# A change to a kernel

A Trainium2 kernel in Tile for eight cores. Each change is traced through the code before it is run; then its result is given, and at the end why.

## The inputs

From the reference program:

~~~python
D_MODEL = 2048
BATCH = 1
SEQ = 512
DEPTH = 1
CHUNK = 64
N_META = 16
QB = 128
N_BUCKETS = 32
MAX_DISTANCE = 128
A_HEADS = 8
A_HEAD_DIM = 128
KV_RANK = 256
IDX_HEADS = 16
IDX_DIM = 64
TOPK_MAX = 256
B_HEADS = 8
B_QK_DIM = 64
B_V_DIM = 128
A_WIDTH = A_HEADS * A_HEAD_DIM
B_WIDTH = B_HEADS * B_V_DIM
IN_SIZES = (A_WIDTH, KV_RANK, A_WIDTH, IDX_HEADS * IDX_DIM, IDX_DIM, IDX_HEADS,
            2 * B_HEADS * B_QK_DIM, 2 * B_HEADS * B_QK_DIM, B_WIDTH, B_WIDTH,
            D_MODEL, D_MODEL)
IN_WIDTH = (3 * A_WIDTH + KV_RANK + IDX_HEADS * IDX_DIM + IDX_DIM + IDX_HEADS
            - A_WIDTH + 4 * B_HEADS * B_QK_DIM + 2 * B_WIDTH + 2 * D_MODEL)
EPS = 1e-6
kernel_name = "chunk_causal_dsa_diffattn_gated_hybrid"
_drawn_inputs = setup_float32
def setup_float32(seed: int = 0) -> dict:
    key = jax.random.key(0)
    ks = jax.random.split(key, 18)
    f32 = jnp.float32
    nrm = lambda k, shape, s: jax.random.normal(k, shape, f32) * s
    L = DEPTH
    return {
        "x": nrm(ks[0], (BATCH, SEQ, D_MODEL), 1.0),
        "meta_tokens": nrm(ks[1], (N_META, D_MODEL), 1.0),
        "rel_bias": nrm(ks[2], (N_BUCKETS, A_HEADS + B_HEADS), 0.5),
        "pre_norm_w": 1.0 + nrm(ks[3], (L, D_MODEL), 0.02),
        "w_in": nrm(ks[4], (L, D_MODEL, IN_WIDTH), D_MODEL ** -0.5),
        "kv_norm_w": 1.0 + nrm(ks[5], (L, KV_RANK), 0.02),
        "w_uk": nrm(ks[6], (L, KV_RANK, A_HEADS, A_HEAD_DIM), KV_RANK ** -0.5),
        "w_uv": nrm(ks[7], (L, KV_RANK, A_HEADS, A_HEAD_DIM), KV_RANK ** -0.5),
        "idx_k_norm_w": 1.0 + nrm(ks[8], (L, IDX_DIM), 0.02),
        "idx_k_norm_b": nrm(ks[9], (L, IDX_DIM), 0.02),
        "diff_lambda": nrm(ks[10], (L, 4, B_QK_DIM), 0.1),
        "diff_subln_w": 1.0 + nrm(ks[11], (L, B_V_DIM), 0.02),
        "w_o_a": nrm(ks[12], (L, A_WIDTH, D_MODEL), A_WIDTH ** -0.5),
        "w_o_b": nrm(ks[13], (L, B_WIDTH, D_MODEL), B_WIDTH ** -0.5),
        "w_out": nrm(ks[14], (L, D_MODEL, D_MODEL), D_MODEL ** -0.5),
        "post_norm_w": 1.0 + nrm(ks[15], (L, D_MODEL), 0.02),
    }
def setup_float32(seed=0):
    import zlib
    import numpy as np
    out = dict(_drawn_inputs(seed))
    spreads = {}
    factors = {'kv_norm_w': 8.0,
     'idx_k_norm_w': 4.185,
     'idx_k_norm_b': 4.735,
     'diff_subln_w': 3.893,
     'post_norm_w': 3.881}
    for name, (base, spread) in spreads.items():
        noise = np.random.default_rng([zlib.crc32(name.encode()), seed]).standard_normal(out[name].shape)
        drawn = base * np.exp(spread * noise) if base else spread * noise
        out[name] = __import__('jax').numpy.asarray(drawn.astype(out[name].dtype))
    for name, factor in factors.items():
        out[name] = (out[name] * factor).astype(out[name].dtype)
    return out
def setup_inputs():
    return {k: jnp.asarray(v).astype(jnp.bfloat16) for k, v in setup_float32(0).items()}
~~~

## The kernel

This version passes the check below.

~~~python
import math
import numpy as np
import ml_dtypes
import concourse.bass as bass
from concourse import mybir
BF = mybir.dt.bfloat16
F16 = mybir.dt.float16
F32 = mybir.dt.float32
ACT = mybir.ActivationFunctionType
OP = mybir.AluOpType
GROUP = [list(range(8))]
EPS = 1e-6
NEG = -1e30
T = 528
MAX8 = (("core_a", "core_b", "hbm"))
def input_shard_spec():
    return {
        "x": (None, MAX8, None),
        "w_uk": (None, None, MAX8, None),
        "w_uv": (None, None, MAX8, None),
        "w_o_a": (None, None, MAX8),
        "w_o_b": (None, None, MAX8),
        "w_out": (None, None, MAX8),
        "post_norm_w": (None, MAX8),
    }
def _onehot():
    rel = np.arange(-527, 129)
    n = np.abs(rel)
    large = 8 + np.floor(np.log(np.maximum(n, 1) / 8.0) / math.log(16.0) * 8 + 1e-9).astype(int)
    b = np.where(rel > 0, 16, 0) + np.where(n < 8, n, np.minimum(large, 15))
    oh = np.zeros((32, 656), np.float32)
    oh[b, np.arange(656)] = 1.0
    return oh.astype(ml_dtypes.bfloat16)
def _rankmask():
    m = np.zeros((8, T), np.float32)
    for c in range(8):
        m[c, 80 + 64 * c:] = NEG
    return m
def kernel(tc, ins, outs):
    with tc.sbuf_pool(name="sb", bufs=1) as sb, tc.psum_pool(name="ps", bufs=1) as ps, tc.manual_schedule():
        _body(tc, ins, outs, sb, ps)
def _body(tc, ins, outs, sb, ps):
    nc = tc.nc
    x = ins["x"]
    w_in = ins["w_in"]
    ds = bass.ds
    pe, act, dve, pool = nc.tensor, nc.scalar, nc.vector, nc.gpsimd
    c_ident = nc.inline_tensor(np.eye(128, dtype=np.float32), "c_ident")
    c_onehot = nc.inline_tensor(_onehot(), "c_onehot")
    c_rmask = nc.inline_tensor(_rankmask(), "c_rmask")
    fd = nc.dram_tensor("fd", [128, 656], BF)
    fd2 = nc.dram_tensor("fd2", [128, 656], BF)
    def mm_ps(dt=F32):
        return ps.tile([128, 512 if dt == F32 else 1024], dt, tag="mm", bufs=3, name="mmps")
    def s_ps(dt=F32):
        return ps.tile([128, 1024], dt, tag="s", bufs=2, name="sps")
    def po_ps():
        return ps.tile([128, 512], F32, tag="po", bufs=1, name="pops")
    def rsq(dst, src, n, p0, p1, w=1):
        dve.tensor_scalar(dst, src, 1.0 / n, EPS, OP.mult, OP.add)
        pool.tensor_tensor(dst, dst, mhalf[p0:p1, 0:w], OP.pow)
    kto = sb.tile([128, 2, 64], F16, tag="w1", bufs=4, name="kto")
    kto2 = sb.tile([128, 2, 64], F16, name="kto2")
    own = sb.tile([80, 2048], BF, tag="w1", bufs=4, name="own")
    nc.sync.dma_start(out=own[0:64, :], in_=x[0])
    nc.sync.dma_start(out=own[64:80, :], in_=ins["meta_tokens"][:, :])
    idf = sb.tile([128, 128], F32, name="idf")
    act.dma_start(out=idf[:], in_=c_ident[:, :])
    gin = sb.tile([16, 128], BF, name="gin")
    act.dma_start(out=gin[:], in_=ins["pre_norm_w"][0].rearrange("(k p) -> k p", p=128))
    wr = w_in[0].rearrange("(k p) c -> p k c", p=128)
    w_ck = sb.tile([128, 16, 256], BF, tag="wo", bufs=1, name="w_ck")
    nc.sync.dma_start(out=w_ck[:], in_=wr[:, :, 1024:1280])
    w_iq = []
    for c in range(4):
        w = sb.tile([128, 4, 1104], BF, tag="w2", bufs=4, name="w_iq")
        nc.sync.dma_start(out=w[:], in_=wr[:, 4 * c:4 * c + 4, 2304:3408])
        w_iq.append(w)
        if c == 1:
            pid = nc.sync.partition_id()
            rbc = sb.tile([32, 2], BF, name="rbc")
            nc.sync.dma_start(out=rbc[:, 0:1], in_=ins["rel_bias"][:, ds(pid, 1)])
            nc.sync.dma_start(out=rbc[:, 1:2], in_=ins["rel_bias"][:, ds(pid + 8, 1)])
            oneh = sb.tile([32, 656], BF, name="oneh")
            nc.sync.dma_start(out=oneh[:], in_=c_onehot[:, :])
    def win_cols(base, width):
        return w_in[0, :, ds(base + pid * width, width)].rearrange("(k p) c -> p k c", p=128)
    def w1(base, nm):
        w = sb.tile([128, 16, 128], BF, tag="w1", bufs=4, name=nm)
        nc.sync.dma_start(out=w[:], in_=win_cols(base, 128))
        return w
    def w2(src, nm):
        w = sb.tile([128, 16, 256], BF, tag="w2", bufs=4, name=nm)
        nc.sync.dma_start(out=w[:], in_=src)
        return w
    w_kb = w1(4432, "w_kb")
    w_vb = sb.tile([128, 16, 128], BF, tag="w1", bufs=4, name="w_vb")
    rmask = sb.tile([64, T], F32, name="rmask")
    nc.sync.dma_start(out=rmask[:], in_=c_rmask[ds(pid, 1), :].broadcast_to([64, T]))
    scr = sb.tile([128, 8], F32, name="scr")
    dve.memset(scr[:], 0.0)
    act.activation(scr[:, 0:4], scr[:, 4:8], ACT.Exp)
    kvw = sb.tile([80, 256], BF, name="kvw")
    act.dma_start(out=kvw[:], in_=ins["kv_norm_w"][0].partition_broadcast(80))
    iknw = sb.tile([80, 64], BF, name="iknw")
    act.dma_start(out=iknw[:], in_=ins["idx_k_norm_w"][0].partition_broadcast(80))
    iknb = sb.tile([80, 64], BF, name="iknb")
    act.dma_start(out=iknb[:], in_=ins["idx_k_norm_b"][0].partition_broadcast(80))
    zeros = sb.tile([128, 512], F16, name="zeros")
    dve.memset(zeros[:], 0.0)
    onesf = sb.tile([80, 128], F32, name="onesf")
    dve.memset(onesf[:], 1.0)
    mhalf = sb.tile([128, 8], F32, name="mhalf")
    dve.memset(mhalf[:], -0.5)
    idb = sb.tile([128, 128], BF, name="idb")
    idh = sb.tile([128, 128], F16, name="idh")
    gT = sb.tile([128, 16], F32, name="gT")
    uT = sb.tile([128, 16, T], F16, tag="big", bufs=1, name="uT")
    uhl = sb.tile([128, 16, 2, 80], F16, name="uhl")
    hr64 = sb.tile([64, 8, 256], BF, name="hr64")
    KT = sb.tile([128, 4, T], F16, name="KT")
    SMr = sb.tile([64, 8, T], BF, name="SMr")
    def warm(n):
        for i in range(n):
            pe.matmul(pw_[:], zeros[:, 0:128], zeros[:], start=True, stop=True)
    with tc.collective(replica_groups=GROUP, shared_outs=[uT[:], hr64[:], KT[:], SMr[:]], sems=5) as cc:
        sem = cc.sems
        spq = s_ps()
        spk = s_ps()
        pck = spk[:, 0:512]
        pik = spk[:, 512:1024]
        pw_ = po_ps()
        for g in range(2):
            pe.matmul(spq[:, 512 * g:512 * g + 512], zeros[:, 0:128], zeros[:], start=True, stop=False, skip_group_check=True)
        warm(5)
        dve.tensor_copy(idb[:], idf[:])
        pg = mm_ps(BF)
        pe.transpose(pg[:, 0:16], gin[:], idb[0:16, 0:16])
        dve.tensor_copy(gT[:], pg[:, 0:16])
        sqj = sb.tile([80, 2048], BF, tag="t4", bufs=1, name="sqj")
        st_own = sb.tile([80, 2], F32, name="st_own")
        act.activation(sqj[:, 0:1152], own[:, 0:1152], ACT.Square, accum_out=st_own[:, 0:1])
        dve.tensor_tensor_reduce(sqj[:, 1152:2048], own[:, 1152:2048], own[:, 1152:2048], 1.0, 0.0, OP.mult, OP.add, st_own[:, 1:2])
        tmpf = sb.tile([128, 4, 320], F32, tag="t5", bufs=1, name="tmpf")
        tv = [tmpf[:, c, :].rearrange("p (k f) -> p k f", k=4) for c in range(4)]
        def t1(c):
            p = mm_ps(BF)
            for k in range(4):
                pe.transpose(p[:, 80 * k:80 * k + 80], own[:, 128 * (4 * c + k):128 * (4 * c + k) + 128], idb[0:80, 0:80])
            dve.tensor_tensor(tv[c], p[:, 0:320].rearrange("p (k f) -> p k f", k=4),
                              gT[:, 4 * c:4 * c + 4].unsqueeze(2).broadcast_to([128, 4, 80]), OP.mult)
        dve.tensor_tensor(st_own[:, 0:1], st_own[:, 0:1], st_own[:, 1:2], OP.add)
        rsq(st_own[:, 0:1], st_own[:, 0:1], 2048, 0, 80)
        t1(0)
        t1(1)
        diag = sb.tile([80, 80], F32, name="diag")
        dve.tensor_scalar(diag[:], idf[0:80, 0:80], st_own[:, 0:1], None, OP.mult)
        warm(3)
        pr = mm_ps()
        pe.matmul(pr[:, 0:80], onesf[:], diag[:], start=True, stop=True)
        t1(2)
        Rb = sb.tile([128, 80], F32, name="Rb")
        dve.tensor_copy(Rb[:], pr[:, 0:80])
        warm(2)
        def t2(c):
            dve.tensor_tensor(tv[c], tv[c], Rb[:].unsqueeze(1).broadcast_to([128, 4, 80]), OP.mult)
            act.copy(uhl[:, 4 * c:4 * c + 4, 0, :], tv[c])
        t2(0)
        t1(3)
        for c in range(1, 4):
            t2(c)
        for c in range(4):
            dve.tensor_tensor(uhl[:, 4 * c:4 * c + 4, 1, :], tv[c], uhl[:, 4 * c:4 * c + 4, 0, :], OP.subtract)
        dve.tensor_copy(idh[:], idf[:])
        act.copy(uT[:, :, 0:16], uhl[:, :, 0, 64:80])
        for h in range(2):
            inc = cc.remote_dma_broadcast_einops(uT[:, 8 * h:8 * h + 8, 16:T], uhl[:, 8 * h:8 * h + 8, 0, 0:64],
                                                 remote_sem=sem[0], repeat="R p k c -> S p k (R c)")
        cc.wait_inc(sem[0], 2 * inc, acquire=[uT[:, :, 16:T]])
        for hl in range(2):
            for k in range(16):
                pe.matmul(pck[0:80, 0:256], uhl[:, k, hl, :], w_ck[:, k, :], start=hl + k == 0, stop=hl + k == 16)
        st_c = sb.tile([80, 1], F32, name="st_c")
        jk = sb.tile([80, 256], F32, name="jk")
        act.activation(jk[:], pck[0:80, 0:256], ACT.Square, accum_out=st_c[:])
        rsq(st_c[:], st_c[:], 256, 0, 80)
        pk = sb.tile([80, 4, 128], F16, name="pk")
        dve.scalar_tensor_tensor(pk[:, 2:4, :].rearrange("p a b -> p (a b)"), pck[0:80, 0:256], st_c[:, 0:1], kvw[:], OP.mult, OP.mult)
        def send_keys(f0, i, src):
            p = mm_ps(F16)
            for f in range(2):
                pe.transpose(p[:, 80 * f:80 * f + 80], pk[:, f0 + f, :], idh[0:80, 0:80])
            pv = p[:, 0:160].rearrange("p (f c) -> p f c", f=2)
            dve.tensor_copy(src[:], pv[:, :, 0:64])
            act.copy(KT[:, f0:f0 + 2, 0:16], pv[:, :, 64:80])
            inc = cc.remote_dma_broadcast_einops(KT[:, f0:f0 + 2, 16:T], src[:], remote_sem=sem[i], repeat="R p f c -> S p f (R c)")
            cc.wait_inc(sem[i], inc, acquire=[KT[:, f0:f0 + 2, 16:T]])
        for c in range(4):
            for k in range(4):
                for hl in range(2):
                    pe.matmul(pik[0:80, 0:80], uhl[:, 4 * c + k, hl, :], w_iq[c][:, k, 1024:1104], start=c + k + hl == 0, stop=c + k + hl == 7)
            for R in range(8):
                for k in range(4):
                    pe.matmul(spq[:, 128 * R:128 * R + 128], w_iq[c][:, k, 128 * R:128 * R + 128],
                              uhl[:, 4 * c + k, :, 0:64], start=False, stop=c + k == 6, skip_group_check=True)
        iw2 = sb.tile([128, 8], F32, name="iw2")
        iwb = sb.tile([64, 8], F32, name="iwb")
        iwv = pik[0:64, 64:80].rearrange("p (j e h) -> p j e h", j=4, e=2)
        dve.tensor_copy(iw2[0:64, :].rearrange("p (j h) -> p j h", j=4), iwv[:, :, 0, :])
        mu = sb.tile([80, 2], F32, name="mu")
        ikc = sb.tile([80, 64], F32, name="ikc")
        dve.tensor_scalar(ikc[:], pik[0:80, 0:64], -1.0 / 64, None, OP.mult, OP.add, accum_out=mu[:, 0:1])
        dve.tensor_copy(iwb[:].rearrange("p (j h) -> p j h", j=4), iwv[:, :, 1, :])
        pi = mm_ps()
        pe.matmul(pi[64:128, 0:8], idf[0:64, 0:64], iwb[:], start=True, stop=True)
        dve.tensor_scalar(ikc[:], pik[0:80, 0:64], mu[:, 0:1], None, OP.add)
        act.activation(jk[:, 0:64], ikc[:], ACT.Square, accum_out=mu[:, 1:2])
        rsq(mu[:, 1:2], mu[:, 1:2], 64, 0, 80)
        dve.scalar_tensor_tensor(ikc[:], ikc[:], mu[:, 1:2], iknw[:], OP.mult, OP.mult)
        dve.tensor_tensor(ikc[:], ikc[:], iknb[:], OP.add)
        dve.tensor_copy(pk[:, 0, 0:64], ikc[:])
        dve.tensor_copy(pk[:, 0, 64:128], ikc[:])
        for e in range(2):
            dve.tensor_tensor(pk[:, 1, 64 * e:64 * e + 64], ikc[:], pk[:, 0, 0:64], OP.subtract)
        act.copy(iw2[64:128, :], pi[64:128, 0:8])
        rb2 = sb.tile([32, 2, 128], BF, name="rb2")
        dve.tensor_copy(rb2[:], rbc[:].unsqueeze(2).broadcast_to([32, 2, 128]))
        F = []
        for i, dr in ((1, fd), (0, fd2)):
            fsb = sb.tile([128, 656], BF, tag="fsb", bufs=2, name="fsb")
            for c0, c1 in ((0, 512), (512, 656)):
                pf = mm_ps()
                pe.matmul(pf[:, 0:c1 - c0], rb2[:, i, :], oneh[:, c0:c1], start=True, stop=True)
                act.copy(fsb[:, c0:c1], pf[:, 0:c1 - c0])
            nc.sync.dma_start(out=dr[:, :], in_=fsb[:])
            Ft = sb.tile([128, T], BF, name="F%d" % i)
            F.append(Ft)
        FB, FA = F
        send_keys(0, 2, kto)
        send_keys(2, 3, kto2)
        inc = cc.remote_dma_broadcast_einops(hr64[:], own[0:64, :].rearrange("p (s c) -> p s c", s=8),
                                             remote_sem=sem[1], rearrange="R p S c -> S p R c")
        cc.wait_inc(sem[1], inc, acquire=[hr64[:]])
        iqr = sb.tile([128, 8, 2, 64], F16, name="iqr")
        for g in range(2):
            pq = spq[:, 512 * g:512 * g + 512].rearrange("p (r h q) -> p r h q", r=4, h=2)
            iql = sb.tile([128, 4, 64], F32, tag="iql", bufs=2, name="iql")
            act.copy(iql[:], pq[:, :, 1, :])
            dve.tensor_tensor(iql[:], pq[:, :, 0, :], iql[:], OP.add)
            act.copy(iqr[:, 4 * g:4 * g + 4, 0, :], iql[:])
            dve.tensor_tensor(iqr[:, 4 * g:4 * g + 4, 1, :], iql[:], iqr[:, 4 * g:4 * g + 4, 0, :], OP.subtract)
        w_qb = sb.tile([128, 16, 128], BF, tag="w1", bufs=4, name="w_qb")
        w_zb = sb.tile([128, 16, 128], BF, tag="w1", bufs=4, name="w_zb")
        nc.sync.dma_start(out=w_qb[:], in_=win_cols(3408, 128))
        nc.sync.dma_start(out=w_vb[:], in_=win_cols(5456, 128))
        lp = sb.tile([128, 4, 64], BF, name="lp")
        nc.sync.dma_start(out=lp[:], in_=ins["diff_lambda"][0].partition_broadcast(128))
        slw = sb.tile([128, 128], BF, name="slw")
        nc.sync.dma_start(out=slw[:], in_=ins["diff_subln_w"][0].partition_broadcast(128))
        wuk = sb.tile([128, 2, 128], BF, name="wuk")
        nc.sync.dma_start(out=wuk[:], in_=ins["w_uk"][0, :, 0, :].rearrange("(k p) c -> p k c", p=128))
        wuv = sb.tile([128, 2, 128], BF, name="wuv")
        nc.sync.dma_start(out=wuv[:], in_=ins["w_uv"][0, :, 0, :].rearrange("(k p) c -> p k c", p=128))
        nc.sync.dma_start(out=w_zb[:], in_=win_cols(6480, 128))
        nc.sync.dma_start(out=FB[:], in_=bass.AP(tensor=fd, offset=127, ap=[[655, 128], [1, T]]))
        nc.sync.dma_start(out=FA[:], in_=bass.AP(tensor=fd2, offset=127, ap=[[655, 128], [1, T]]))
        w_gb = w2(win_cols(9552, 256), "w_gb")
        w_qa = w1(0, "w_qa")
        w_ga = w2(win_cols(7504, 256), "w_ga")
        w_za = w1(1280, "w_za")
        w_o = sb.tile([128, 16, 256], BF, tag="w2", bufs=4, name="w_o")
        nc.sync.dma_start(out=w_o[:, 0:8, :], in_=ins["w_o_b"][0].rearrange("(k p) c -> p k c", p=128))
        nc.sync.dma_start(out=w_o[:, 8:16, :], in_=ins["w_o_a"][0].rearrange("(k p) c -> p k c", p=128))
        w_ou = w2(ins["w_out"][0].rearrange("(k p) c -> p k c", p=128), "w_ou")
        pw = sb.tile([128, 256], BF, name="pw")
        nc.sync.dma_start(out=pw[:], in_=ins["post_norm_w"][0].partition_broadcast(128))
        hres = sb.tile([128, 4, 256], BF, name="hres")
        for e in range(2):
            nc.sync.dma_start(out=hres[64 * e:64 * e + 64, :, :], in_=hr64[:].rearrange("p (t e) c -> p t e c", e=2)[:, :, e, :])
        qb = sb.tile([128, 512], F16, name="qb")
        kb = sb.tile([128, T], F16, name="kb")
        vb = sb.tile([128, 5, 128], F16, name="vb")
        qa = sb.tile([128, 512], F16, name="qa")
        ka = sb.tile([128, T], F16, name="ka")
        va = sb.tile([128, 5, 128], F16, name="va")
        szb = sb.tile([128, 4, 128], F16, name="szb")
        sza = sb.tile([128, 4, 128], F16, name="sza")
        sgb = sb.tile([128, 2, 512], F16, name="sgb")
        sga = sb.tile([128, 2, 512], F16, name="sga")
        def colmm(w, done):
            p = mm_ps()
            for q in range(4):
                for k in range(4 * q, 4 * q + 4):
                    pe.matmul(p[:], w[:, k, :], uT[:, k, 16:T], start=k == 0, stop=k == 15)
                if q == 3:
                    done(p)
                yield
        def tokmm(w, done):
            p = mm_ps()
            for s in range(4):
                for k in range(16):
                    pe.matmul(p[:, 128 * s:128 * s + 128], uT[:, k, 16 + 128 * s:144 + 128 * s], w[:, k, :], start=k == 0, stop=k == 15)
                if s == 3:
                    done(p)
                yield
        def scaled(dst, sc_):
            return lambda p: act.activation(dst, p[:], ACT.Copy, scale=sc_)
        def meta_mm(fn, dst, M):
            p = mm_ps()
            for k in range(16):
                fn(p, k)
            act.copy(dst, p[0:M, 0:16] if M == 128 else p[0:16, 0:128])
        def silu2(sz):
            def done(p):
                th = sb.tile([128, 512], F16, tag="th", bufs=2, name="th")
                act.activation(th[:], p[:], ACT.Tanh, scale=0.5)
                dve.scalar_tensor_tensor(sz[:].rearrange("p t d -> p (t d)"), th[:], 1.0, p[:], OP.add, OP.mult)
            return done
        def sig(g, m):
            def done(p):
                act.activation(g[:, m, :], p[:], ACT.Tanh, scale=0.5)
                dve.tensor_scalar(g[:, m, :], g[:, m, :], 0.5, 0.5, OP.mult, OP.add)
            return done
        def kvA():
            p = s_ps()
            for n in range(2):
                for k in range(2):
                    pe.matmul(p[:, 512 * n:512 * n + 264], wuk[:, k, :], KT[:, 2 + k, 264 * n:264 * n + 264], start=k == 0, stop=k == 1)
            act.copy(ka[:].rearrange("p (n f) -> p n f", n=2), p[:].rearrange("p (n f) -> p n f", n=2)[:, :, 0:264])
            p = mm_ps()
            p0 = mm_ps()
            for k in range(2):
                pe.matmul(p0[0:16, 0:128], KT[:, 2 + k, 0:16], wuv[:, k, :], start=k == 0, stop=k == 1)
            for s in range(4):
                for k in range(2):
                    pe.matmul(p[:, 128 * s:128 * s + 128], KT[:, 2 + k, 16 + 128 * s:144 + 128 * s], wuv[:, k, :], start=k == 0, stop=k == 1)
            act.activation(va[:, 1:5, :].rearrange("p a b -> p (a b)"), p[:], ACT.Copy, scale=0.5)
            act.activation(va[0:16, 0, :], p0[0:16, 0:128], ACT.Copy, scale=0.5)
        def chain():
            yield from colmm(w_kb, lambda p: act.copy(kb[:, 16:T], p[:]))
            meta_mm(lambda p, k: pe.matmul(p[:, 0:16], w_kb[:, k, :], uT[:, k, 0:16], start=k == 0, stop=k == 15), kb[:, 0:16], 128)
            yield
            yield from colmm(w_qb, scaled(qb[:], 0.125))
            yield from tokmm(w_vb, lambda p: act.copy(vb[:, 1:5, :].rearrange("p a b -> p (a b)"), p[:]))
            meta_mm(lambda p, k: pe.matmul(p[0:16, 0:128], uT[:, k, 0:16], w_vb[:, k, :], start=k == 0, stop=k == 15), vb[0:16, 0, :], 16)
            yield
            yield from tokmm(w_zb, silu2(szb))
            yield from colmm(w_gb[:, :, 0:128], sig(sgb, 0))
            yield from colmm(w_qa, scaled(qa[:], 128.0 ** -0.5))
            yield from tokmm(w_za, silu2(sza))
            yield from colmm(w_gb[:, :, 128:256], sig(sgb, 1))
            yield from colmm(w_ga[:, :, 0:128], sig(sga, 0))
            yield from colmm(w_ga[:, :, 128:256], sig(sga, 1))
        it = chain()
        def f(n):
            for _ in range(n):
                next(it, None)
        acc = sb.tile([128, T], F32, name="acc")
        for j in range(4):
            sp = [s_ps(), s_ps()]
            for hp in range(2):
                for n in range(2):
                    for a, b in ((0, 0), (1, 0), (0, 1)):
                        for e in range(2):
                            pe.matmul(sp[hp][64 * e:64 * e + 64, 512 * n:512 * n + 264],
                                      iqr[64 * hp:64 * hp + 64, 2 * j + e, a, :],
                                      KT[64 * hp:64 * hp + 64, b, 264 * n:264 * n + 264],
                                      start=(a, b) == (0, 0), stop=(a, b) == (0, 1), skip_group_check=True)
            for hp in range(2):
                rl = sb.tile([128, T], F32, tag="L", bufs=4, name="rl")
                act.activation(rl[:].rearrange("p (n f) -> p n f", n=2),
                               sp[hp][:].rearrange("p (n f) -> p n f", n=2)[:, :, 0:264], ACT.Relu)
                h = 2 * j + hp
                if h == 0:
                    dve.tensor_scalar(acc[:], rl[:], iw2[:, 0:1], None, OP.mult)
                else:
                    dve.scalar_tensor_tensor(acc[:], rl[:], iw2[:, h:h + 1], acc[:], OP.mult, OP.add)
            f((0, 2, 2, 1)[j])
        lj = sb.tile([128, 64], F32, name="lj")
        ls = sb.tile([128, 4], F32, name="ls")
        dve.tensor_tensor_reduce(lj[:], lp[:, 0, :], lp[:, 1, :], 1.0, 0.0, OP.mult, OP.add, ls[:, 0:1])
        dve.tensor_tensor_reduce(lj[:], lp[:, 2, :], lp[:, 3, :], 1.0, 0.0, OP.mult, OP.add, ls[:, 1:2])
        act.activation(ls[:, 2:4], ls[:, 0:2], ACT.Exp)
        fold = sb.tile([128, 64], F32, name="fold")
        dve.tensor_tensor(fold[:], idf[:, 0:64], idf[:, 64:128], OP.add)
        dve.memset(FB[0:64, 464:528], NEG)
        f(1)
        pfold = s_ps()
        for n in range(2):
            pe.matmul(pfold[0:64, 512 * n:512 * n + 264], fold[:], acc[:, 264 * n:264 * n + 264], start=True, stop=True)
        sc = sb.tile([64, T], F32, name="sc")
        stk = sb.tile([64, 8], F32, name="stk")
        pfv = pfold[0:64, :].rearrange("p (n f) -> p n f", n=2)[:, :, 0:264]
        scv = sc[:].rearrange("p (n f) -> p n f", n=2)
        dve.tensor_scalar(scv, pfv, 1.0, None, OP.mult, OP.min, accum_out=stk[:, 0:1])
        dve.tensor_tensor_reduce(sc[:], sc[:], rmask[:], 1.0, -3e38, OP.add, OP.max, stk[:, 1:2])
        dve.tensor_tensor(stk[:, 2:3], stk[:, 1:2], stk[:, 0:1], OP.subtract)
        dve.tensor_scalar(stk[:, 2:3], stk[:, 2:3], 1e-20, None, OP.max)
        dve.reciprocal(stk[:, 2:3], stk[:, 2:3])
        dve.tensor_scalar(sc[:], sc[:], stk[:, 0:1], stk[:, 2:3], OP.subtract, OP.mult)
        NST = 18
        tt = stk[:, 3:4]
        cnt = stk[:, 4:5]
        dve.memset(tt, 0.5)
        scj = sb.tile([64, T], BF, name="scj")
        state = [0]
        def count():
            dve.tensor_scalar(scj[:], sc[:], tt, None, OP.is_ge, OP.add, accum_out=cnt)
        def step(n=1):
            for _ in range(n):
                i = state[0]
                if i >= NST:
                    return
                st = 2.0 ** -(i + 2)
                dve.tensor_scalar(cnt, cnt, 131.5, 2 * st, OP.is_ge, OP.mult)
                dve.scalar_tensor_tensor(tt, cnt, -st, tt, OP.add, OP.add)
                if i < NST - 1:
                    count()
                state[0] = i + 1
        count()
        nlam = sb.tile([128, 1], F32, name="nlam")
        dve.tensor_tensor(nlam[:], ls[:, 3:4], ls[:, 2:3], OP.subtract)
        dve.tensor_scalar(nlam[:], nlam[:], -0.2, None, OP.add)
        def pieces(t):
            w = 144 + 128 * t
            return [(0, w)] if w <= 512 else [(0, 264), (264, 264)]
        def soft(sps, t, Fs):
            w = 144 + 128 * t
            st = sb.tile([128, 4], F32, tag="smst", bufs=6, name="smst")
            L = sb.tile([128, T], F32, tag="L", bufs=4, name="L")
            f0 = 384 - 128 * t
            if w <= 512:
                o, i0, i1 = L[:, 0:w], sps[:, 0:w], Fs[:, f0:f0 + w]
            else:
                o = L[:].rearrange("p (n f) -> p n f", n=2)
                i0 = sps[:].rearrange("p (n f) -> p n f", n=2)[:, :, 0:264]
                i1 = Fs[:].rearrange("p (n f) -> p n f", n=2)
            dve.tensor_tensor_reduce(o, i0, i1, -1.0, 3e38, OP.add, OP.min, st[:, 0:1])
            P = sb.tile([128, T], F16, tag="P", bufs=4, name="P")
            act.activation(P[:, 0:w], L[:, 0:w], ACT.Exp, bias=st[:, 0:1], scale=-1.0, accum_out=st[:, 1:2])
            return P, st
        def pt_mm(P, t):
            pt = mm_ps(F16)
            pe.transpose(pt[0:16, 0:128], P[:, 0:16], idh[:])
            for s in range(t + 1):
                pe.transpose(pt[:, 128 + 128 * s:256 + 128 * s], P[:, 16 + 128 * s:144 + 128 * s], idh[:])
            PT = sb.tile([128, 640], F16, tag="PT", bufs=3, name="PT")
            act.copy(PT[0:16, 0:128], pt[0:16, 0:128])
            act.copy(PT[:, 128:256 + 128 * t], pt[:, 128:256 + 128 * t])
            return PT
        def pv_mm(PT, t, V, po):
            for s in range(-1, t + 1):
                kp = 16 if s < 0 else 128
                pe.matmul(po[:, 128 * t:128 * t + 128], PT[0:kp, 128 + 128 * s:256 + 128 * s], V[0:kp, s + 1, :],
                          start=s < 0, stop=s == t, skip_group_check=True)
        def b_scores(t):
            sps = [s_ps(), s_ps()]
            for n, (c0, cw) in enumerate(pieces(t)):
                for i in range(2):
                    pe.matmul(sps[i][:, 512 * n:512 * n + cw], qb[64 * i:64 * i + 64, 128 * t:128 * t + 128], kb[64 * i:64 * i + 64, c0:c0 + cw],
                              start=True, stop=True)
            return sps
        pob = po_ps()
        f(4)
        sps = b_scores(0)
        f(3)
        for t in range(4):
            w = 144 + 128 * t
            step()
            P1, s1 = soft(sps[0], t, FB)
            step()
            P2, s2 = soft(sps[1], t, FB)
            step()
            if t < 3:
                sps = b_scores(t + 1)
            dve.reciprocal(s1[:, 2:3], s1[:, 1:2])
            dve.tensor_scalar(P1[:, 0:w], P1[:, 0:w], s1[:, 2:3], None, OP.mult)
            dve.reciprocal(s2[:, 2:3], s2[:, 1:2])
            dve.tensor_tensor(s2[:, 3:4], s2[:, 2:3], nlam[:], OP.mult)
            step()
            dve.scalar_tensor_tensor(P1[:, 0:w], P2[:, 0:w], s2[:, 3:4], P1[:, 0:w], OP.mult, OP.add)
            f(2)
            PT = pt_mm(P1, t)
            f(2)
            pv_mm(PT, t, vb, pob)
        step(NST)
        dve.tensor_scalar(tt, tt, -(2.0 ** -(NST + 1)), None, OP.add)
        SM = sb.tile([64, T], BF, name="SM")
        dve.tensor_scalar(SM[:], sc[:], tt, NEG, OP.is_lt, OP.mult)
        inc = cc.remote_dma_broadcast_einops(SMr[:], SM[:], remote_sem=sem[4], repeat="R p f -> S p R f")
        cc.wait_inc(sem[4], inc, acquire=[SMr[:]])
    gbr = sb.tile([128, 8, 512], BF, name="gbr")
    gar_t = sb.tile([128, 2, 8, 256], BF, tag="wo", bufs=1, name="gar")
    gar = [gar_t[:, h, :, :] for h in range(2)]
    mixr = [sb.tile([128, 16, 256], BF, name="mixr%d" % h) for h in range(2)]
    gated = [sb.tile([128, 512], BF, name="gated%d" % i) for i in range(2)]
    gT_ = [sb.tile([128, 512], BF, name="gT%d" % i) for i in range(2)]
    def gate_T(i, t0, t1):
        p = mm_ps(BF)
        for t in range(t0, t1):
            pe.transpose(p[:, 128 * t:128 * t + 128], gated[i][:, 128 * t:128 * t + 128], idb[:])
        act.copy(gT_[i][:, 128 * t0:128 * t1], p[:, 128 * t0:128 * t1])
    with tc.collective(replica_groups=GROUP, shared_outs=[gbr[:], gar_t[:], mixr[0][:], mixr[1][:]], sems=5) as cc:
        sem = cc.sems
        kvA()
        sq4 = sb.tile([128, 4], F32, name="sq4")
        oj = sb.tile([128, 512], BF, name="oj")
        for t in range(4):
            act.activation(oj[:, 128 * t:128 * t + 128], pob[:, 128 * t:128 * t + 128], ACT.Square, accum_out=sq4[:, t:t + 1])
        rsq(sq4[:], sq4[:], 128, 0, 128, 4)
        szw = sb.tile([128, 4, 128], F16, name="szw")
        dve.tensor_tensor(szw[:], szb[:], slw[:].unsqueeze(1).broadcast_to([128, 4, 128]), OP.mult)
        dve.tensor_scalar(szw[:], szw[:], 0.4, None, OP.mult)
        for t in range(4):
            dve.scalar_tensor_tensor(gated[0][:, 128 * t:128 * t + 128], pob[:, 128 * t:128 * t + 128], sq4[:, t:t + 1], szw[:, t, :], OP.mult, OP.mult)
        f(3)
        gate_T(0, 0, 4)
        inc = cc.remote_dma_broadcast_einops(gbr[:], gT_[0][:], remote_sem=sem[0], repeat="R p f -> S p R f")
        cc.wait_inc(sem[0], inc, acquire=[gbr[:]])
        f(1)
        poa = po_ps()
        def a_scores(t):
            sp = s_ps()
            for n, (c0, cw) in enumerate(pieces(t)):
                pe.matmul(sp[:, 512 * n:512 * n + cw], qa[:, 128 * t:128 * t + 128], ka[:, c0:c0 + cw], start=True, stop=False, skip_group_check=True)
                for e in range(2):
                    pe.matmul(sp[64 * e:64 * e + 64, 512 * n:512 * n + cw], idb[0:64, 0:64], SMr[:, 2 * t + e, c0:c0 + cw],
                              start=False, stop=e == 1, skip_group_check=True)
            P, st = soft(sp, t, FA)
            dve.reciprocal(st[:, 2:3], st[:, 1:2])
            return P, st
        def a_gate(t, st):
            dve.scalar_tensor_tensor(gated[1][:, 128 * t:128 * t + 128], poa[:, 128 * t:128 * t + 128], st[:, 2:3], sza[:, t, :], OP.mult, OP.mult)
        def a_send(h):
            gate_T(1, 2 * h, 2 * h + 2)
            inc = cc.remote_dma_broadcast_einops(gar[h], gT_[1][:, 256 * h:256 * h + 256], remote_sem=sem[1 + h], repeat="R p f -> S p R f")
            cc.wait_inc(sem[1 + h], inc, acquire=[gar[h]])
        mb = sb.tile([128, 2, 512], F32, tag="t5", bufs=1, name="mb")
        def y_b(m):
            p = mm_ps()
            for k in range(8):
                pe.matmul(p[:], w_o[:, k, 128 * m:128 * m + 128], gbr[:, k, :], start=k == 0, stop=k == 7)
            dve.tensor_tensor(mb[:, m, :], p[:], sgb[:, m, :], OP.mult)
        mix = [sb.tile([128, 2, 256], BF, name="mix%d" % h) for h in range(2)]
        def y_a(h):
            c = slice(256 * h, 256 * h + 256)
            for m in range(2):
                p = mm_ps()
                for k in range(8):
                    pe.matmul(p[:, 0:256], w_o[:, 8 + k, 128 * m:128 * m + 128], gar[h][:, k, :], start=k == 0, stop=k == 7)
                ma = sb.tile([128, 256], F32, tag="ma", bufs=2, name="ma")
                dve.tensor_tensor(ma[:], p[:, 0:256], sga[:, m, c], OP.mult)
                dve.tensor_tensor(mix[h][:, m, :], mb[:, m, c], ma[:], OP.add)
            inc = cc.remote_dma_broadcast_einops(mixr[h][:], mix[h][:], remote_sem=sem[3 + h], repeat="R p m c -> S p (R m) c")
            cc.wait_inc(sem[3 + h], inc, acquire=[mixr[h][:]])
        A0 = a_scores(0)
        A1 = a_scores(1)
        f(1)
        PT0 = pt_mm(A0[0], 0)
        f(1)
        pv_mm(PT0, 0, va, poa)
        a_gate(0, A0[1])
        A2 = a_scores(2)
        PT1 = pt_mm(A1[0], 1)
        f(1)
        pv_mm(PT1, 1, va, poa)
        a_gate(1, A1[1])
        A3 = a_scores(3)
        PT2 = pt_mm(A2[0], 2)
        f(1)
        a_send(0)
        pv_mm(PT2, 2, va, poa)
        a_gate(2, A2[1])
        PT3 = pt_mm(A3[0], 3)
        f(4)
        pv_mm(PT3, 3, va, poa)
        a_gate(3, A3[1])
        y_b(0)
        a_send(1)
        f(100)
        y_b(1)
        y_a(0)
        y_a(1)
    sto = [sb.tile([128, 1], F32, name="sto%d" % t) for t in range(4)]
    osb = sb.tile([128, 4, 256], F32, tag="t4", bufs=1, name="osb")
    str_ = [sb.tile([128, 8, 1], F32, name="str%d" % t) for t in range(4)]
    fin = sb.tile([128, 4, 256], BF, name="fin")
    finr_t = sb.tile([128, 4, 2048], BF, tag="big", bufs=1, name="finr")
    finr = [finr_t[:, t, :] for t in range(4)]
    rso = sb.tile([128, 4], F32, name="rso")
    with tc.collective(replica_groups=GROUP, shared_outs=[a[:] for a in str_] + [finr_t[:]], sems=8) as cc:
        sem = cc.sems
        def out_mm(t):
            p = mm_ps()
            for k in range(16):
                pe.matmul(p[:, 0:256], mixr[t // 2][:, k, 128 * (t % 2):128 * (t % 2) + 128], w_ou[:, k, :], start=k == 0, stop=k == 15)
            j = sb.tile([128, 256], F32, tag="oj2", bufs=2, name="oj2")
            act.activation(j[:], p[:, 0:256], ACT.Square, accum_out=sto[t][:])
            dve.tensor_tensor(osb[:, t, :], p[:, 0:256], pw[:], OP.mult)
            inc = cc.remote_dma_broadcast_einops(str_[t][:], sto[t][:], remote_sem=sem[t], repeat="R p f -> S p R f")
            cc.wait_inc(sem[t], inc, acquire=[str_[t][:]])
        def finish(t):
            dve.tensor_reduce(rso[:, t:t + 1], str_[t][:].rearrange("p r f -> p f r"), mybir.AxisListType.X, OP.add)
            rsq(rso[:, t:t + 1], rso[:, t:t + 1], 2048, 0, 128)
            dve.scalar_tensor_tensor(fin[:, t, :], osb[:, t, :], rso[:, t:t + 1], hres[:, t, :], OP.mult, OP.add)
            inc = cc.remote_dma_broadcast_einops(finr[t], fin[:, t, :], remote_sem=sem[4 + t], repeat="R p c -> S p (R c)")
            cc.wait_inc(sem[4 + t], inc, acquire=[finr[t]])
            nc.sync.dma_start(out=outs[0][0, 128 * t:128 * t + 128, :], in_=finr[t])
        out_mm(0)
        out_mm(1)
        finish(0)
        out_mm(2)
        finish(1)
        out_mm(3)
        finish(2)
        finish(3)
~~~

## The check

Each version is built for the chip and then run in the instruction-level simulator with its race detector on. The run must end, and the outputs must be finite and agree with the reference within bounds. A version can fail by a data race, a semaphore race, a deadlock, NaN or inf, wrong values, a read of memory that it has not written, or a refusal by the build. The simulator fills memory that was never written with NaN and refuses most reads of bytes that still belong to an earlier tile. Tile gives a tile its slot at its first write; tiles of one tag take their slots in the order in which the code first writes them, while other ready work may be reordered; a deadlock over slots is found when the kernel is built.

## Change 1, to the kernel above

~~~diff
--- before.py
+++ after.py
@@ -3,6 +3,7 @@
 import ml_dtypes
 import concourse.bass as bass
 from concourse import mybir
+from concourse.replica_groups import PhysicalAddress, get_dma_mask_from_physical, logical_to_physical_core_id
 BF = mybir.dt.bfloat16
 F16 = mybir.dt.float16
 F32 = mybir.dt.float32
@@ -61,7 +62,7 @@
         pool.tensor_tensor(dst, dst, mhalf[p0:p1, 0:w], OP.pow)
     kto = sb.tile([128, 2, 64], F16, tag="w1", bufs=4, name="kto")
     kto2 = sb.tile([128, 2, 64], F16, name="kto2")
-    own = sb.tile([80, 2048], BF, tag="w1", bufs=4, name="own")
+    own = sb.tile([80, 2048], BF, tag="t4", bufs=1, name="own")
     nc.sync.dma_start(out=own[0:64, :], in_=x[0])
     nc.sync.dma_start(out=own[64:80, :], in_=ins["meta_tokens"][:, :])
     idf = sb.tile([128, 128], F32, name="idf")
@@ -95,6 +96,7 @@
         return w
     w_kb = w1(4432, "w_kb")
     w_vb = sb.tile([128, 16, 128], BF, tag="w1", bufs=4, name="w_vb")
+    w_zb = sb.tile([128, 16, 128], BF, tag="w1", bufs=4, name="w_zb")
     rmask = sb.tile([64, T], F32, name="rmask")
     nc.sync.dma_start(out=rmask[:], in_=c_rmask[ds(pid, 1), :].broadcast_to([64, T]))
     scr = sb.tile([128, 8], F32, name="scr")
@@ -127,8 +129,7 @@
         sem = cc.sems
         spq = s_ps()
         spk = s_ps()
-        pck = spk[:, 0:512]
-        pik = spk[:, 512:1024]
+        pik = spk[:, 0:512]
         pw_ = po_ps()
         for g in range(2):
             pe.matmul(spq[:, 512 * g:512 * g + 512], zeros[:, 0:128], zeros[:], start=True, stop=False, skip_group_check=True)
@@ -137,10 +138,11 @@
         pg = mm_ps(BF)
         pe.transpose(pg[:, 0:16], gin[:], idb[0:16, 0:16])
         dve.tensor_copy(gT[:], pg[:, 0:16])
-        sqj = sb.tile([80, 2048], BF, tag="t4", bufs=1, name="sqj")
+        sqa = sb.tile([80, 1056], BF, tag="L", bufs=4, name="sqa")
+        sqb = sb.tile([80, 992], BF, tag="L", bufs=4, name="sqb")
         st_own = sb.tile([80, 2], F32, name="st_own")
-        act.activation(sqj[:, 0:1152], own[:, 0:1152], ACT.Square, accum_out=st_own[:, 0:1])
-        dve.tensor_tensor_reduce(sqj[:, 1152:2048], own[:, 1152:2048], own[:, 1152:2048], 1.0, 0.0, OP.mult, OP.add, st_own[:, 1:2])
+        act.activation(sqa[:], own[:, 0:1056], ACT.Square, accum_out=st_own[:, 0:1])
+        dve.tensor_tensor_reduce(sqb[:], own[:, 1056:2048], own[:, 1056:2048], 1.0, 0.0, OP.mult, OP.add, st_own[:, 1:2])
         tmpf = sb.tile([128, 4, 320], F32, tag="t5", bufs=1, name="tmpf")
         tv = [tmpf[:, c, :].rearrange("p (k f) -> p k f", k=4) for c in range(4)]
         def t1(c):
@@ -177,6 +179,7 @@
             inc = cc.remote_dma_broadcast_einops(uT[:, 8 * h:8 * h + 8, 16:T], uhl[:, 8 * h:8 * h + 8, 0, 0:64],
                                                  remote_sem=sem[0], repeat="R p k c -> S p k (R c)")
         cc.wait_inc(sem[0], 2 * inc, acquire=[uT[:, :, 16:T]])
+        pck = mm_ps()
         for hl in range(2):
             for k in range(16):
                 pe.matmul(pck[0:80, 0:256], uhl[:, k, hl, :], w_ck[:, k, :], start=hl + k == 0, stop=hl + k == 16)
@@ -250,9 +253,11 @@
             act.copy(iqr[:, 4 * g:4 * g + 4, 0, :], iql[:])
             dve.tensor_tensor(iqr[:, 4 * g:4 * g + 4, 1, :], iql[:], iqr[:, 4 * g:4 * g + 4, 0, :], OP.subtract)
         w_qb = sb.tile([128, 16, 128], BF, tag="w1", bufs=4, name="w_qb")
-        w_zb = sb.tile([128, 16, 128], BF, tag="w1", bufs=4, name="w_zb")
         nc.sync.dma_start(out=w_qb[:], in_=win_cols(3408, 128))
+        nc.sync.dma_start(out=FB[:], in_=bass.AP(tensor=fd, offset=127, ap=[[655, 128], [1, T]]))
+        nc.sync.dma_start(out=FA[:], in_=bass.AP(tensor=fd2, offset=127, ap=[[655, 128], [1, T]]))
         nc.sync.dma_start(out=w_vb[:], in_=win_cols(5456, 128))
+        nc.sync.dma_start(out=w_zb[:], in_=win_cols(6480, 128))
         lp = sb.tile([128, 4, 64], BF, name="lp")
         nc.sync.dma_start(out=lp[:], in_=ins["diff_lambda"][0].partition_broadcast(128))
         slw = sb.tile([128, 128], BF, name="slw")
@@ -261,13 +266,10 @@
         nc.sync.dma_start(out=wuk[:], in_=ins["w_uk"][0, :, 0, :].rearrange("(k p) c -> p k c", p=128))
         wuv = sb.tile([128, 2, 128], BF, name="wuv")
         nc.sync.dma_start(out=wuv[:], in_=ins["w_uv"][0, :, 0, :].rearrange("(k p) c -> p k c", p=128))
-        nc.sync.dma_start(out=w_zb[:], in_=win_cols(6480, 128))
-        nc.sync.dma_start(out=FB[:], in_=bass.AP(tensor=fd, offset=127, ap=[[655, 128], [1, T]]))
-        nc.sync.dma_start(out=FA[:], in_=bass.AP(tensor=fd2, offset=127, ap=[[655, 128], [1, T]]))
+        w_qa = w1(0, "w_qa")
         w_gb = w2(win_cols(9552, 256), "w_gb")
-        w_qa = w1(0, "w_qa")
+        w_za = w1(1280, "w_za")
         w_ga = w2(win_cols(7504, 256), "w_ga")
-        w_za = w1(1280, "w_za")
         w_o = sb.tile([128, 16, 256], BF, tag="w2", bufs=4, name="w_o")
         nc.sync.dma_start(out=w_o[:, 0:8, :], in_=ins["w_o_b"][0].rearrange("(k p) c -> p k c", p=128))
         nc.sync.dma_start(out=w_o[:, 8:16, :], in_=ins["w_o_a"][0].rearrange("(k p) c -> p k c", p=128))
@@ -345,9 +347,9 @@
             meta_mm(lambda p, k: pe.matmul(p[0:16, 0:128], uT[:, k, 0:16], w_vb[:, k, :], start=k == 0, stop=k == 15), vb[0:16, 0, :], 16)
             yield
             yield from tokmm(w_zb, silu2(szb))
-            yield from colmm(w_gb[:, :, 0:128], sig(sgb, 0))
             yield from colmm(w_qa, scaled(qa[:], 128.0 ** -0.5))
             yield from tokmm(w_za, silu2(sza))
+            yield from colmm(w_gb[:, :, 0:128], sig(sgb, 0))
             yield from colmm(w_gb[:, :, 128:256], sig(sgb, 1))
             yield from colmm(w_ga[:, :, 0:128], sig(sga, 0))
             yield from colmm(w_ga[:, :, 128:256], sig(sga, 1))
@@ -375,7 +377,7 @@
                     dve.tensor_scalar(acc[:], rl[:], iw2[:, 0:1], None, OP.mult)
                 else:
                     dve.scalar_tensor_tensor(acc[:], rl[:], iw2[:, h:h + 1], acc[:], OP.mult, OP.add)
-            f((0, 2, 2, 1)[j])
+            f((0, 1, 1, 1)[j])
         lj = sb.tile([128, 64], F32, name="lj")
         ls = sb.tile([128, 4], F32, name="ls")
         dve.tensor_tensor_reduce(lj[:], lp[:, 0, :], lp[:, 1, :], 1.0, 0.0, OP.mult, OP.add, ls[:, 0:1])
@@ -384,7 +386,7 @@
         fold = sb.tile([128, 64], F32, name="fold")
         dve.tensor_tensor(fold[:], idf[:, 0:64], idf[:, 64:128], OP.add)
         dve.memset(FB[0:64, 464:528], NEG)
-        f(1)
+        f(2)
         pfold = s_ps()
         for n in range(2):
             pe.matmul(pfold[0:64, 512 * n:512 * n + 264], fold[:], acc[:, 264 * n:264 * n + 264], start=True, stop=True)
@@ -471,6 +473,7 @@
             step()
             P2, s2 = soft(sps[1], t, FB)
             step()
+            f(1)
             if t < 3:
                 sps = b_scores(t + 1)
             dve.reciprocal(s1[:, 2:3], s1[:, 1:2])
@@ -500,7 +503,10 @@
         for t in range(t0, t1):
             pe.transpose(p[:, 128 * t:128 * t + 128], gated[i][:, 128 * t:128 * t + 128], idb[:])
         act.copy(gT_[i][:, 128 * t0:128 * t1], p[:, 128 * t0:128 * t1])
-    with tc.collective(replica_groups=GROUP, shared_outs=[gbr[:], gar_t[:], mixr[0][:], mixr[1][:]], sems=5) as cc:
+    sto = [sb.tile([128, 1], F32, name="sto%d" % t) for t in range(4)]
+    str_ = [sb.tile([128, 8, 1], F32, name="str%d" % t) for t in range(4)]
+    finr = [sb.tile([128, 2048], BF, tag="w1", bufs=4, name="finr") for t in range(4)]
+    with tc.collective(replica_groups=GROUP, shared_outs=[gbr[:], gar_t[:], mixr[0][:], mixr[1][:]] + [a[:] for a in str_ + finr], sems=13) as cc:
         sem = cc.sems
         kvA()
         sq4 = sb.tile([128, 4], F32, name="sq4")
@@ -581,15 +587,9 @@
         y_b(1)
         y_a(0)
         y_a(1)
-    sto = [sb.tile([128, 1], F32, name="sto%d" % t) for t in range(4)]
-    osb = sb.tile([128, 4, 256], F32, tag="t4", bufs=1, name="osb")
-    str_ = [sb.tile([128, 8, 1], F32, name="str%d" % t) for t in range(4)]
-    fin = sb.tile([128, 4, 256], BF, name="fin")
-    finr_t = sb.tile([128, 4, 2048], BF, tag="big", bufs=1, name="finr")
-    finr = [finr_t[:, t, :] for t in range(4)]
-    rso = sb.tile([128, 4], F32, name="rso")
-    with tc.collective(replica_groups=GROUP, shared_outs=[a[:] for a in str_] + [finr_t[:]], sems=8) as cc:
-        sem = cc.sems
+        osb = sb.tile([128, 4, 256], F32, tag="t4", bufs=1, name="osb")
+        fin = sb.tile([128, 4, 256], BF, name="fin")
+        rso = sb.tile([128, 4], F32, name="rso")
         def out_mm(t):
             p = mm_ps()
             for k in range(16):
@@ -597,15 +597,28 @@
             j = sb.tile([128, 256], F32, tag="oj2", bufs=2, name="oj2")
             act.activation(j[:], p[:, 0:256], ACT.Square, accum_out=sto[t][:])
             dve.tensor_tensor(osb[:, t, :], p[:, 0:256], pw[:], OP.mult)
-            inc = cc.remote_dma_broadcast_einops(str_[t][:], sto[t][:], remote_sem=sem[t], repeat="R p f -> S p R f")
-            cc.wait_inc(sem[t], inc, acquire=[str_[t][:]])
+            inc = cc.remote_dma_broadcast_einops(str_[t][:], sto[t][:], remote_sem=sem[5 + t], repeat="R p f -> S p R f")
+            cc.wait_inc(sem[5 + t], inc, acquire=[str_[t][:]])
+        def to_rank0(t):
+            for arm in tc.SwitchCoreId([mybir.EngineType.Pool], n=256):
+                rank = arm.logical % 8
+                base = arm.logical - rank
+                root = logical_to_physical_core_id(base, arm.node_id_4)
+                me = logical_to_physical_core_id(arm.logical, arm.node_id_4)
+                if rank == 0:
+                    n = sum(bin(get_dma_mask_from_physical(logical_to_physical_core_id(base + q, arm.node_id_4), root)).count("1") for q in range(1, 8))
+                    cc.wait_inc(sem[9 + t], n, acquire=[finr[t][:]])
+                else:
+                    pa = PhysicalAddress.from_phys(root, node_id=arm.node_id_4)
+                    cc.remote_dma(finr[t][:, 256 * rank:256 * rank + 256], fin[:, t, :], remote_sem=sem[9 + t],
+                                  pid=pa.pnc, routing_id=pa.rid, dma_engine_mask=get_dma_mask_from_physical(me, root))
         def finish(t):
             dve.tensor_reduce(rso[:, t:t + 1], str_[t][:].rearrange("p r f -> p f r"), mybir.AxisListType.X, OP.add)
             rsq(rso[:, t:t + 1], rso[:, t:t + 1], 2048, 0, 128)
             dve.scalar_tensor_tensor(fin[:, t, :], osb[:, t, :], rso[:, t:t + 1], hres[:, t, :], OP.mult, OP.add)
-            inc = cc.remote_dma_broadcast_einops(finr[t], fin[:, t, :], remote_sem=sem[4 + t], repeat="R p c -> S p (R c)")
-            cc.wait_inc(sem[4 + t], inc, acquire=[finr[t]])
-            nc.sync.dma_start(out=outs[0][0, 128 * t:128 * t + 128, :], in_=finr[t])
+            act.copy(finr[t][:, 0:256], fin[:, t, :])
+            to_rank0(t)
+            nc.sync.dma_start(out=outs[0][0, 128 * t:128 * t + 128, :], in_=finr[t][:])
         out_mm(0)
         out_mm(1)
         finish(0)
~~~

### Trace

1. The diff, hunk by hunk.
- An import of core-address helpers.
- `own` moves from tag `w1` to `t4`.
- The `w_zb` tile() call moves up; its first write stays later.
- `pik` becomes `spk[:, 0:512]`, and `pck` becomes an `mm_ps()` tile.
- `sqj` becomes `sqa` and `sqb` in tag `L`.
- SP DMA order: FB, FA and `w_zb` move earlier; `w_qa` now precedes `w_gb`, and `w_za` precedes `w_ga`.
- Chain order: `w_qa` and `w_za` now run before the first half of `w_gb`. The f() counts change to (0,1,1,1), 2, and one extra f(1) per t.
- The third collective merges into the second with `sems=13`; `finr` becomes four `w1` tiles.
- The broadcast of `fin` becomes `to_rank0`, after `act.copy(finr[t][:, 0:256], fin[:, t, :])`.

2. `own` in `t4`: 2048 bf16 values are 4096 B, and `osb` is 4·256·4 = 4096 B. The last read of `own` is the send into `hr64`, in the first collective. `osb` is first written in `out_mm(0)`, in the second. With one buffer the order is own, then osb, so the slot closes.

3. `sqa` and `sqb` in `L`: the slot is 528·4 = 2112 B, `sqa` is 1056·2 = 2112 B and `sqb` 992·2 = 1984 B. The column ranges 0:1056 and 1056:2048 cover the row once, so the sum of squares is complete. They are not read later, and `rl` may take their slots.

4. PSUM: mm has 3 banks, s has 2·2, po has 1, total 8, unchanged. `pck` starts at hl=0, k=0 and stops at hl+k=16, which only hl=1, k=15 meets. `pik` starts at 0 and stops at 7, which only c=3, k=3, hl=1 meets. The groups sit in separate banks, so neither `start` clears the other's bits. `pck` is read by the Square and by the `scalar_tensor_tensor` into `pk`, both before the mm tiles of `send_keys`. The earlier mm tiles are evacuated by DVE operations that do not need `pck`.

5. Slots of `w1`, by first write: `w_kb`, `kto`, `w_qb`, `w_vb` fill four. Does `w_zb`, the fifth, block SP for ever? `kto` is finished with once its send has read it, and that depends on no later weight. `w_qa` then needs `w_kb`, whose last reads are chain steps 1 to 5; `w_za` needs another release, such as `w_qb` after step 9. Those steps need only weights loaded earlier on SP. `lp`, `wuk` and `wuv` are also issued before the first such wait. No cycle is visible.

6. FB and FA read `fd` and `fd2` sooner after their writes. The Trainium skill's page DMA: Bandwidth & Descriptors says that sharing a queue does not order a read behind a write; only the completion semaphore does. Here Tile tracks RAW dependencies and generates the semaphores. The reads stay on the same DRAM tensors after the same writes, and no wait of a removed block carried that edge. Closed as far as the printed lines show.

7. Chain steps: kb 1–4, its meta 5, qb 6–9, vb 10–13, its meta 14, zb 15–18, qa 19–22, za 23–26, gb0 27–30, gb1 31–34, ga 35–42.
- The j loop gives 0+1+1+1 = 3, f(2) gives 5, f(4) gives 9. `b_scores(0)` therefore comes exactly after `done` of `qb`, because the ninth next() runs `done` before yielding.
- f(3) gives 12. At t=0, f(1), f(2), f(2) reach 17, so `vb` and its meta row (14) precede `pv_mm`.
- t=1 reaches 22, t=3 reaches 32. `szb`, `qa` and `sza` are all complete before the second collective.
- `sgb` m=0 is complete at 30, before `y_b(0)`; the f(4) before `pv_mm(PT3, 3, va, poa)` finishes `sga` before `y_a`.

8. Does the live chain tile exhaust mm? At step 32 gb1 holds one bank; `kvA` takes `p` and `p0`, three in all. Each of the latter is evacuated by ACT without further PE work. During B, the chain tile and `pt` make two. The added f(1) precedes `b_scores(t+1)`, whose s slots are freed by the DVE reductions in `soft`; the f(1) matmuls do not gate those. Closed.

9. Do the `finr` tiles collide with live weights when peers may write? The last `w1` reader is `w_za` at step 26, and the collective opens after step 32. All four slots have their final readers issued before entry. Each `finr` is 2048·2 = 4096 B, equal to 16·128·2. They are listed in `shared_outs`, the same mechanism that hands `gar_t` the old `w_ck` slot. `uT` no longer shares `big`. The SBUF total does not grow visibly.

10. Semaphores: 0 is for gbr, 1–2 for gar, 3–4 for mixr, 5–8 for `str_`, 9–12 for `finr`, which makes 13 with each index used for one transfer set. `wait_inc(sem[9 + t], n)` sums the popcounts of the masks from ranks 1 to 7 to the root. Each sender passes the same function of `me` and `root`. The DMA page has each participating engine post +1 after its data, so the arithmetic agrees. The body of `remote_dma` is not printed.

11. Pool order: rank 0 waits in `finish(0)` for the other seven. Each of those needs `str_[0]`, sent in `out_mm(0)` by every rank before its `finish(0)`. Rank 0's later `out_mm(2)` is not needed for that. The same holds at t=1, and at t=3, where `finish(3)` follows `out_mm(3)` everywhere. No cycle.

12. Destinations: rank r sends [128,256] to columns 256r:256r+256, so rank 7 ends at 2048. Rank 0 fills 0:256 by ACT, from SBUF to SBUF with legal operands. On rank 0 the output DMA follows the acquire over all of `finr[t]`.

13. On ranks 1–7, who writes columns 256:2048? No printed line does. The unconditional `dma_start(out=outs[0]..., in_=finr[t][:])` still reads them there. Would the check refuse this? The slot's bytes were physically written as weights, so they are finite and not the NaN fill. `finr` is handed the slot through `shared_outs` at entry, after its last weight reader, so the bytes need not still belong to an earlier tile. Those ranks' outputs are certainly not the result. Whether the comparison takes rank 0's output or all replicas is not printed. The name `to_rank0` shows that the gather is meant for one rank. This place stays open.

14. Merging the collectives also removes a boundary. `mixr` is still acquired by `wait_inc(sem[3 + h])` before `out_mm`, and `str_` has its own storage, so no wait is lost.

15. Weighing: slots, chain counts, banks and semaphore sums close. The riskiest new access is the output read of `finr` on ranks 1–7, where G or F would follow if stale ownership or all replicas are checked. For rank 0 it is closed by `cc.wait_inc(sem[9 + t], n, acquire=[finr[t][:]])`. The forecast is a pass, with that access as the main doubt.

Verdict before the run: it passes the check (chance of passing: 63 in 100).

### Result

The version read memory that it had not written, or went out of bounds.

~~~text
concourse.bass_interp.WorkerFailure: Worker process crashed during simulation: 2 (exit code 1), 3 (exit code 1)
Worker 2 raised RuntimeError: Attempt to read data for sbuf tensor finr_1215 (id: 144) accessed memory that's potentially conflicting with
- w_vb_130 (line 98, id: 19)
(The other workers' errors are in this exception's `raised`, and on stderr.)
~~~

## Why change 1 failed

Another version passed the same check. Against the failing version:

~~~diff
--- before.py
+++ after.py
@@ -600,7 +600,7 @@
             inc = cc.remote_dma_broadcast_einops(str_[t][:], sto[t][:], remote_sem=sem[5 + t], repeat="R p f -> S p R f")
             cc.wait_inc(sem[5 + t], inc, acquire=[str_[t][:]])
         def to_rank0(t):
-            for arm in tc.SwitchCoreId([mybir.EngineType.Pool], n=256):
+            for arm in tc.SwitchCoreId([mybir.EngineType.Pool, mybir.EngineType.SP], n=256):
                 rank = arm.logical % 8
                 base = arm.logical - rank
                 root = logical_to_physical_core_id(base, arm.node_id_4)
@@ -608,6 +608,7 @@
                 if rank == 0:
                     n = sum(bin(get_dma_mask_from_physical(logical_to_physical_core_id(base + q, arm.node_id_4), root)).count("1") for q in range(1, 8))
                     cc.wait_inc(sem[9 + t], n, acquire=[finr[t][:]])
+                    nc.sync.dma_start(out=outs[0][0, 128 * t:128 * t + 128, :], in_=finr[t][:])
                 else:
                     pa = PhysicalAddress.from_phys(root, node_id=arm.node_id_4)
                     cc.remote_dma(finr[t][:, 256 * rank:256 * rank + 256], fin[:, t, :], remote_sem=sem[9 + t],
@@ -618,7 +619,6 @@
             dve.scalar_tensor_tensor(fin[:, t, :], osb[:, t, :], rso[:, t:t + 1], hres[:, t, :], OP.mult, OP.add)
             act.copy(finr[t][:, 0:256], fin[:, t, :])
             to_rank0(t)
-            nc.sync.dma_start(out=outs[0][0, 128 * t:128 * t + 128, :], in_=finr[t][:])
         out_mm(0)
         out_mm(1)
         finish(0)
~~~

The faulting line is `nc.sync.dma_start(out=outs[0][0, 128 * t:128 * t + 128, :], in_=finr[t][:])`, which follows `to_rank0(t)` on every rank. It reads all 2048 columns.

On rank 2, `finr[t]` gets only columns 0:256, from `act.copy`. That rank's `cc.remote_dma` writes the root's buffer, so 1792 columns, 3584 bytes per partition, have no local writer.

By first writes, the four `w1` slots last held `w_vb`, `w_zb`, `w_qa` and `w_za`. The unwritten bytes still belong to such a tile; the message names `w_vb`, likely met by `finr[0]`, since `w_vb` is finished with first.

The deciding rule comes from the check and the message: most reads of bytes still owned by an earlier tile are refused, and this DMA's read is one of them. After the join the DMA waits for the largest announced count, padded on the other ranks; that orders it but writes nothing.

The original kernel's `repeat="R p c -> S p (R c)"` filled every column on every core.

The repair moves the DMA into the `rank == 0` arm, adds `SP` to the switch and deletes the common DMA. This cures the fault: no other rank reads `finr`.

A chip would store weight bytes to `outs` from seven ranks. Whether that spoils the result depends on whether `outs` is shared, which is not printed; not run.

The trace in hindsight. Step 13 found the place, then let it go: "the bytes need not still belong to an earlier tile." It assumed that `shared_outs` at entry clears a slot's old ownership, which no line shows. The stated check says that most reads of bytes still belonging to an earlier tile are refused, and step 13 itself had found no writer for columns 256:2048 on ranks 1–7. Those two facts were enough before the run; step 9 cleared only the timing of the weights' readers.

Step 13's other question, whether all replicas are compared, comes later than the refused read. Step 15 narrowed its closing line to rank 0 while the DMA ran on all ranks.

Step 11, on Pool order, is also wrong in "rank 0 waits in `finish(0)`": `cc.wait_inc` executes nothing on Pool there and holds later users of the acquired buffer. Its finding of no cycle stands. The chain counts in step 7 recount correctly. No second definite fault was named.

To carry over. When a broadcast becomes a gather to one rank, check every consumer left outside the rank arm: on the other ranks, list who writes each byte it reads, since a wait or `shared_outs` entry is not such a write.
